# A change to a kernel

A Trainium2 kernel in Tile. Each change is traced through the code before it is run; then its result is given, and at the end why.

## The inputs

From the reference program:

~~~python
D_MODEL = 1024
BATCH = 1
SEQ = 512
DEPTH = 2
N_MIXERS = 2
N_A = (DEPTH + 1) // 2
N_B = DEPTH // 2
MLA_HEADS = 16
MLA_Q_RANK = 512
MLA_KV_RANK = 256
MLA_NOPE = 64
MLA_ROPE = 32
MLA_V = 64
MLA_IN = MLA_Q_RANK + MLA_KV_RANK + MLA_ROPE
DSA_HEADS = 16
DSA_KV_HEADS = 4
DSA_GROUP = DSA_HEADS // DSA_KV_HEADS
DSA_HEAD_DIM = 64
IDX_HEADS = 8
IDX_DIM = 64
TOPK_MAX = 256
DSA_IN = (DSA_HEADS * DSA_HEAD_DIM + 2 * DSA_KV_HEADS * DSA_HEAD_DIM
          + IDX_HEADS * IDX_DIM + IDX_DIM + IDX_HEADS)
MEM_LEN = 256
XA_HEADS = 4
XA_HEAD_DIM = D_MODEL // XA_HEADS
FFN_HIDDEN = -(-8 * D_MODEL // (3 * 256)) * 256
REL_BUCKETS = 32
REL_MAX_DIST = 128
Q_BLOCK = 128
ROPE_BASE = 10000.0
LN_EPS = 1e-5
RMS_EPS = 1e-6
ALPHA = (2 * DEPTH) ** 0.25
BETA = (8 * DEPTH) ** -0.25
kernel_name = "hybrid_mla_dsa_deepnorm_block"
gather_rows = jax.vmap(lambda table, idx: table[idx])
_drawn_inputs = setup_inputs
def setup_inputs(seed: int = 0) -> dict:
    key = jax.random.key(seed)
    ks = jax.random.split(key, 24)
    f32 = jnp.float32
    def w(k, shape, fan_in, scale=1.0):
        return jax.random.normal(k, shape, f32) * (fan_in ** -0.5) * scale
    x = jax.random.normal(ks[0], (BATCH, SEQ, D_MODEL), f32)
    mem = jax.random.normal(ks[1], (BATCH, MEM_LEN, D_MODEL), f32)
    offset = jax.random.randint(ks[2], (BATCH, 1), 0, 1024, dtype=jnp.int32)
    positions = (offset + jnp.arange(SEQ, dtype=jnp.int32)[None, :]).astype(jnp.int32)
    rel_bias = jax.random.normal(ks[3], (REL_BUCKETS, DSA_HEADS), f32) * 0.5
    return {
        "x": x,
        "mem": mem,
        "positions": positions,
        "rel_bias": rel_bias,
        "mla_w_in": w(ks[4], (N_A, D_MODEL, MLA_IN), D_MODEL),
        "mla_q_norm": 1.0 + 0.01 * jax.random.normal(ks[5], (N_A, MLA_Q_RANK), f32),
        "mla_w_uq": w(ks[6], (N_A, MLA_Q_RANK, MLA_HEADS * (MLA_NOPE + MLA_ROPE)), MLA_Q_RANK),
        "mla_kv_norm": 1.0 + 0.01 * jax.random.normal(ks[7], (N_A, MLA_KV_RANK), f32),
        "mla_w_ukv": w(ks[8], (N_A, MLA_KV_RANK, MLA_HEADS * (MLA_NOPE + MLA_V)), MLA_KV_RANK),
        "mla_w_o": w(ks[9], (N_A, MLA_HEADS * MLA_V, D_MODEL), MLA_HEADS * MLA_V, BETA),
        "dsa_w_in": w(ks[10], (N_B, D_MODEL, DSA_IN), D_MODEL),
        "dsa_w_o": w(ks[11], (N_B, DSA_HEADS * DSA_HEAD_DIM, D_MODEL), DSA_HEADS * DSA_HEAD_DIM, BETA),
        "xa_w_q": w(ks[12], (DEPTH, D_MODEL, D_MODEL), D_MODEL),
        "xa_w_kv": w(ks[13], (DEPTH, D_MODEL, 2 * D_MODEL), D_MODEL),
        "xa_w_o": w(ks[14], (DEPTH, D_MODEL, D_MODEL), D_MODEL, BETA),
        "ffn_w_in": w(ks[15], (DEPTH, D_MODEL, 2 * FFN_HIDDEN), D_MODEL),
        "ffn_w_down": w(ks[16], (DEPTH, FFN_HIDDEN, D_MODEL), FFN_HIDDEN, BETA),
        "ln_g": 1.0 + 0.01 * jax.random.normal(ks[17], (DEPTH, 3, D_MODEL), f32),
        "ln_b": 0.01 * jax.random.normal(ks[18], (DEPTH, 3, D_MODEL), f32),
    }
def setup_inputs(seed=0):
    import zlib
    import numpy as np
    out = dict(_drawn_inputs(seed))
    spreads = {}
    factors = {'mla_q_norm': 8.0, 'mla_kv_norm': 8.0}
    for name, (base, spread) in spreads.items():
        noise = np.random.default_rng([zlib.crc32(name.encode()), seed]).standard_normal(out[name].shape)
        drawn = base * np.exp(spread * noise) if base else spread * noise
        out[name] = __import__('jax').numpy.asarray(drawn.astype(out[name].dtype))
    for name, factor in factors.items():
        out[name] = (out[name] * factor).astype(out[name].dtype)
    return out
~~~

## The kernel

This version passes the check below. Parts that the changes do not touch are left out, as marked.

~~~python
import math
from contextlib import ExitStack
import numpy as np
import concourse.bass as bass
import concourse.tile as tile
from concourse import mybir
from concourse.masks import make_identity
from concourse._compat import with_exitstack
F32 = mybir.dt.float32
FR = mybir.dt.float32r
I32 = mybir.dt.int32
AF = mybir.ActivationFunctionType
ALU = mybir.AluOpType
AX = mybir.AxisListType
PSUM = bass.MemoryType.PSUM
DRAM = bass.MemoryType.DRAM
P = 128
S = 512
D = 1024
NT = S // P
NK = D // P
MEM = 256
FFN = 2816
NJ = FFN // P
FFN_GROUPS = ((0, 4), (4, 8), (8, 12), (12, 16), (16, 22))
NG = len(FFN_GROUPS) - 1
FS = FFN_GROUPS[NG][0] * P
ALPHA = 4.0 ** 0.25
LN_EPS = 1e-5
RMS_EPS = 1e-6
BIG = 2.0 ** 100
TOPK = 128
GW = 640
WARM = 8
INV_FREQ = [1.0, 0.5623413324356079, 0.3162277638912201, 0.17782793939113617,
# ... lines 36 to 38 left out
BUCKET_LO = [0, 1, 2, 3, 4, 5, 6, 7, 8, 9, 10, 11, 12, 13, 14, 15, 16, 19, 21, 24, 27, 31, 35, 40,
# ... lines 40 to 48 left out
    lo = np.array(BUCKET_LO, np.float32)
    hi = np.concatenate([lo[1:], [np.float32(3e38)]])
    lo[0] = -3e38
# ... lines 52 to 54 left out
    oh = ((d[None] >= lo[:, None]) & (d[None] < hi[:, None])).astype(np.float32)
    return c, oh
@with_exitstack
def tile_hybrid_mla_dsa_deepnorm_block(ctx: ExitStack, tc: tile.TileContext, A: dict, out: bass.AP):
    nc = tc.nc
    cp = ctx.enter_context(tc.tile_pool(name="cp", bufs=1))
    wp = ctx.enter_context(tc.tile_pool(name="wp", bufs=5))
    tp = ctx.enter_context(tc.tile_pool(name="tp", bufs=2))
    pp = ctx.enter_context(tc.tile_pool(name="pp", bufs=4, space=PSUM))
    dp = ctx.enter_context(tc.tile_pool(name="dp", bufs=1, space=DRAM))
    uid = [0]
    def nm(s):
        uid[0] += 1
        return f"{s}_{uid[0]}"
    def t2(dt=F32, shape=(P, 512)):
        return tp.tile(list(shape), dt, tag="t2", name=nm("t2"), bufs=37)
    def t8(dt=FR, shape=(P, 4, 512)):
        return tp.tile(list(shape), dt, tag="t8", name=nm("t8"), bufs=9)
    def small(n=1):
        return tp.tile([P, n], F32, tag="sm", name=nm("sm"), bufs=32)
    def bank(tag, shape=(P, 512)):
        return pp.tile(list(shape), F32, tag=tag, name=nm("ps"))
    def split(h, l, src, eng=None):
        nc.scalar.copy(h, src)
        (eng or nc.vector).tensor_tensor(l, src, h.bitcast(F32), op=ALU.subtract)
    def split_pe(h, l, ps):
        nc.scalar.copy(h, ps)
        nc.tensor.matmul(ps, identn, h, start=False, stop=True, skip_group_check=True)
        nc.scalar.copy(l, ps)
    def chunk(src, shape, eng=None):
        n = int(np.prod(shape[1:]))
        raw = wp.tile([P, 1024], F32, tag="raw", name=nm("raw"), bufs=4)
        nc.sync.dma_start(raw[:, :n], src)
        h = wp.tile([P, 1024], FR, tag="wh", name=nm("wh"))
        l = wp.tile([P, 1024], FR, tag="wl", name=nm("wl"))
        split(h[:, :n], l[:, :n], raw[:, :n], eng)
        if len(shape) == 2:
            return h[:, :n], l[:, :n]
        k = shape[1]
        return (h[:, :n].rearrange("p (k m) -> p k m", k=k), l[:, :n].rearrange("p (k m) -> p k m", k=k))
    def mm3(ps, st, mv, start, stop, more=False):
        nc.tensor.matmul(ps, st[0], mv[0], start=start, stop=False, skip_group_check=more)
        nc.tensor.matmul(ps, st[0], mv[1], start=False, stop=False, skip_group_check=more)
        nc.tensor.matmul(ps, st[1], mv[0], start=False, stop=stop, skip_group_check=more)
    ident = cp.tile([P, P], F32, name="ident")
    make_identity(nc, ident)
    warm = pp.tile([P, 512], F32, tag="b", name="warm")
    for _ in range(WARM):
        nc.tensor.matmul(warm[:, 0:P], ident, ident, start=True, stop=True)
    identr = cp.tile([P, P], FR, name="identr")
    nc.vector.tensor_copy(identr, ident)
    identn = cp.tile([P, P], FR, name="identn")
# ... lines 107 to 111 left out
    cst = cp.tile([P, 8], F32, name="cst")
    mhalf = cp.tile([P, 1], F32, name="mhalf")
    nc.gpsimd.memset(mhalf, -0.5)
    X = [None, None]
    def x_of(tt):
        return X[tt // 2][:, tt % 2]
    def load_x(src):
        for i in range(2):
            X[i] = t8(F32, (P, 2, D))
            nc.sync.dma_start(X[i], src[2 * P * i:2 * P * i + 2 * P, :].rearrange("(t p) d -> p t d", p=P))
    xsp = dp.tile([S, D], F32, name="xsp")
    scr = dp.tile([5, 16, P, GW], F32, name="scr")
    vscr = dp.tile([16, GW], F32, name="vscr")
    flag = cp.tile([1, 1], I32, name="flag")
    ones = cp.tile([P, 1], F32, name="ones")
    nc.gpsimd.memset(ones, 1.0)
    def hi_lo(src, rows, cols):
        res = []
        for op, arg in ((ALU.arith_shift_right, 16), (ALU.bitwise_and, 0xFFFF)):
            i_ = t2(I32)
            f_ = t2()
            nc.vector.tensor_scalar(i_[:rows, :cols], src, arg, None, op0=op)
            nc.vector.tensor_copy(f_[:rows, :cols], i_[:rows, :cols])
            res.append(f_)
        return res
    raw_x = [t8(F32) for _ in range(2)]
    raw_w = [wp.tile([P, 4, 256], F32, tag="raw", name=nm("raw"), bufs=4) for _ in range(2)]
# ... lines 139 to 147 left out
    NR, NC = 73, 7
    def general_bias():
# ... lines 150 to 170 left out
        with tc.If(r != 0):
            pk_, pq_ = t2(I32), tp.tile([P, NT], I32, tag="sm", name=nm("sm"), bufs=32)
# ... lines 173 to 216 left out
        for oh, (lo, hi) in zip(ohs, cols):
            nc.sync.dma_start(oh[0:32, 0:hi - lo], A["onehot"][:, lo:hi])
        yield
        for oh, (lo, hi) in zip(ohs, cols):
# ... lines 221 to 226 left out
    def bias_rows(h):
        dst = scr[0, h]
        nc.sync.dma_start(bass.AP(tensor=dst.tensor, offset=dst.offset, ap=[[GW + 1, P], [1, GW - 1]]),
                          vscr[h:h + 1, 0:GW - 1].broadcast_to((P, GW - 1)))
    def rstd_of(var, scale, eps):
        a = small()
        nc.gpsimd.tensor_scalar(a, var, scale, eps, op0=ALU.mult, op1=ALU.add)
        b = small()
        nc.gpsimd.tensor_tensor(b, a, mhalf, op=ALU.pow)
        return b
    def k_of(tiles, k):
        h, l = tiles[k // 4]
        return h[:, k % 4], l[:, k % 4]
    def load_ln(i, j):
        gb = t8(F32, (P, 2, D))
        nc.sync.dma_start(gb[:, 0], A["ln_g"][i, j:j + 1].broadcast_to((P, D)))
        nc.sync.dma_start(gb[:, 1], A["ln_b"][i, j:j + 1].broadcast_to((P, D)))
        return gb
    LASTS = (((0, 512), (512, 1024)), ((0, 704), (704, 1024)))
    TAIL = ((0, 256), (256, 512))
    class Norm:
        def __init__(self, gb, last=False, spill=False):
            self.gb, self.last, self.spill = gb, last, spill
            self.stats = {}
            self.XT = None if last else [(t8(), t8()) for _ in range(2)]
        def stat(self, tt, n, c0=0, c1=512):
            if tt not in self.stats:
                self.stats[tt] = small(24)
                self.ns = {**getattr(self, "ns", {}), tt: 0}
            i = self.ns[tt]
            self.ns[tt] += 1
            nc.vector.bn_stats(self.stats[tt][:, 6 * i:6 * i + 6], x_of(tt)[:, 512 * n + c0:512 * n + c1])
        def finish(self, tt):
# ... lines 260 to 288 left out
            if self.spill:
                nc.sync.dma_start(xsp[P * tt:P * tt + P, :], x_of(tt))
    def residual(ps, tt, n, first, c0=0, c1=512):
        x = x_of(tt)[:, 512 * n + c0:512 * n + c1]
        ps = ps[:, c0:c1]
        if first:
            nc.vector.scalar_tensor_tensor(x, x, ALPHA, ps, op0=ALU.mult, op1=ALU.add)
        else:
            nc.vector.tensor_tensor(x, x, ps, op=ALU.add)
    def out_proj(src, w, kc, norm, first):
        nk = 2 * kc
        for n in range(2):
            ws = [chunk(w(n, c), (P, 2, 512)) for c in range(kc)] if n else None
            if n == 0:
                ps = [bank("b") for _ in range(NT)]
                for c in range(kc):
                    wh, wl = chunk(w(n, c), (P, 2, 512))
                    for i in range(2):
                        k = 2 * c + i
                        sh, sl = src(k)
                        for tt in range(NT):
                            ts_ = slice(P * tt, P * tt + P)
                            mm3(ps[tt], (sh[:, ts_], sl[:, ts_]), (wh[:, i], wl[:, i]), k == 0, k == nk - 1)
                for tt in range(NT):
                    residual(ps[tt], tt, n, first)
                    if norm:
                        norm.stat(tt, n)
            else:
                for tt in range(NT):
                    ts_ = slice(P * tt, P * tt + P)
                    parts = TAIL if norm.last and tt == NT - 1 else ((0, 512),)
                    for c0, c1 in parts:
                        p1 = bank("b")
                        for k in range(nk):
                            sh, sl = src(k)
                            wh, wl = ws[k // 2]
                            mm3(p1[:, c0:c1], (sh[:, ts_], sl[:, ts_]), (wh[:, k % 2, c0:c1], wl[:, k % 2, c0:c1]), k == 0, k == nk - 1)
                        if tt and c0 == 0:
                            norm.finish(tt - 1)
                        residual(p1, tt, n, first, c0, c1)
                        norm.stat(tt, n, c0, c1)
                norm.finish(NT - 1)
    HALVES = ((0, 256), (256, 512))
    def proj(ps, w, XT, cols):
        for k in range(NK):
            xh, xl = k_of(XT, k)
            mm3(ps[:, cols[0]:cols[1]], (w[0][:, k], w[1][:, k]),
                (xh[:, cols[0]:cols[1]], xl[:, cols[0]:cols[1]]), k == 0, k == NK - 1)
    def proj_tiles(ws, XT, halves):
        pss = [bank("a") for _ in ws]
        if halves:
            for cols in HALVES:
                for ps, w in zip(pss, ws):
                    proj(ps, w, XT, cols)
        else:
            for ps, w in zip(pss, ws):
                proj(ps, w, XT, (0, 512))
        return pss
    class Softmax:
        def __init__(self, parts):
            self.parts = parts
            self.nb, self.sm = small(4), small(4)
        def exp(self, i, src, scale, in1=None):
            Sx, nb = self.parts[i], self.nb[:, i:i + 1]
            if in1 is not None:
                nc.vector.tensor_tensor_reduce(out=Sx, in0=src, in1=in1, op0=ALU.add, op1=ALU.min,
                                               scale=-scale, scalar=3e38, accum_out=nb)
                src, scale = Sx, -1.0
            else:
                nc.vector.tensor_reduce(nb, src, axis=AX.X, op=ALU.max)
                nc.vector.tensor_scalar(nb, nb, -scale, None, op0=ALU.mult)
            nc.scalar.activation(Sx, src, AF.Exp, bias=nb, scale=scale, accum_out=self.sm[:, i:i + 1])
        def bcast(self, dst):
            rc = small(4)
            nc.vector.reciprocal(rc, self.sm)
            nc.gpsimd.tensor_copy(dst, rc.unsqueeze(2).broadcast_to((P, 4, 64)))
            return self.parts
        def normalise(self):
            rc = small(4)
            nc.vector.reciprocal(rc, self.sm)
            for i, Sx in enumerate(self.parts):
                nc.vector.tensor_scalar(Sx, Sx, rc[:, i:i + 1], None, op0=ALU.mult)
            return self.parts
    def ts_of(tt):
        return slice(P * tt, P * tt + P)
    XT = [(t8(), t8()) for _ in range(2)]
# ... lines 375 to 377 left out
    def trig():
# ... lines 379 to 384 left out
        for _ in range(2):
# ... lines 386 to 390 left out
        MAGIC = 1.5 * 2.0 ** 23
# ... lines 392 to 410 left out
    TK, T0, T1 = t2(), t2(), t2()
# ... lines 412 to 414 left out
    for c in range(4):
        h, l = XT[c // 2]
        rx, rw = raw_x[c // 2], raw_w[c // 2]
        if c % 2 == 0:
            wh = wp.tile([P, 4, 256], FR, tag="wh", name=nm("wh"))
            wl = wp.tile([P, 4, 256], FR, tag="wl", name=nm("wl"))
        step = 1 if c == 0 else 2
# ... lines 422 to 443 left out
    steps = trig()
    def rms_t(ps, n, tt, g, dst):
        jk = t2()
        ss = small()
        nc.scalar.activation(jk[:, :n], ps[:, :n], AF.Square, accum_out=ss)
        rs = rstd_of(ss, 1.0 / n, RMS_EPS)
        cn = t2()
        nc.vector.scalar_tensor_tensor(cn[:, :n], ps[:, :n], rs, g, op0=ALU.mult, op1=ALU.mult)
        pt = bank("b", (P, 4, P))
        for k in range(n // P):
            nc.tensor.transpose(pt[:, k], cn[:, P * k:P * k + P], ident)
        ts_ = slice(P * tt, P * tt + P)
        split(dst[0][:, :, ts_], dst[1][:, :, ts_], pt[:, 0:n // P])
    MSC = 96.0 ** -0.5
    wts = {}
    V = {}
    OF = {}
# ... lines 461 to 469 left out
        ts_ = slice(P * kt, P * kt + P)
# ... lines 471 to 476 left out
        ps = bank("a")
# ... lines 478 to 506 left out
        pr, e = h // 2, h % 2
# ... lines 508 to 524 left out
        nc.vector.tensor_tensor(tq, pq, (T0, T1)[e], op=ALU.mult)
# ... lines 526 to 528 left out
    def mla_scores(h, q):
# ... lines 530 to 533 left out
        for qt in range(NT):
            n = P * (qt + 1)
            N = max(n, 256)
# ... lines 537 to 541 left out
    def mla_t(h, sx):
        pr, e = h // 2, h % 2
        if e == 0:
            OF[pr] = t2(), t2(F32, (P, 4, 2, 64))
        of, rb = OF[pr]
        Ss = sx.bcast(rb[:, :, e])
        PT = []
# ... lines 549 to 562 left out
        pr, e = h // 2, h % 2
        of, rb = OF[pr]
# ... lines 565 to 591 left out
    for h in range(16):
        PT = mla_t(h, Ss.pop(h))
# ... lines 594 to 606 left out
    def load_mem():
        m = []
        for c in range(2):
            raw = wp.tile([P, 4, 256], F32, tag="raw", name=nm("raw"), bufs=4)
            nc.sync.dma_start(raw, A["memT"][c])
            for i in range(2):
                h, l = t2(FR, (P, 2, 256)), t2(FR, (P, 2, 256))
                split(h, l, raw[:, 2 * i:2 * i + 2])
                m += [(h[:, 0], l[:, 0]), (h[:, 1], l[:, 1])]
        return m
    def xa_kv(i, hd, m):
        pk = bank("a", (P, 2, 256))
        for dt in range(2):
            wh, wl = chunk(A["xa_k"][i, 2 * hd + dt], (P, NK, P))
            for k in range(NK):
                mm3(pk[:, dt], (wh[:, k], wl[:, k]), m[k], k == 0, k == NK - 1)
        Kt = (t2(FR, (P, 2, 256)), t2(FR, (P, 2, 256)))
        split(Kt[0], Kt[1], pk)
        ws = [chunk(A["xa_v"][i, hd, c], (P, 4, 256)) for c in range(2)]
        pv = bank("a", (P, 2, 256))
        for mt in range(2):
            for k in range(NK):
                ms = slice(P * mt, P * mt + P)
                w = ws[k // 4]
                mm3(pv[:, mt], (m[k][0][:, ms], m[k][1][:, ms]), (w[0][:, k % 4], w[1][:, k % 4]), k == 0, k == NK - 1)
        Vt = (t2(FR, (P, 2, 256)), t2(FR, (P, 2, 256)))
        split(Vt[0], Vt[1], pv)
        return Kt, Vt
    def cross(i, XT, m, kv0):
        OT = []
        kvs = {0: kv0}
        def q_proj(hd):
            ws = [chunk(A["xa_q"][i, 2 * hd + dt], (P, NK, P)) for dt in range(2)]
            pq = proj_tiles(ws, XT, hd == 0)
            Q = []
            for dt in range(2):
                q = (t2(FR), t2(FR))
                split(q[0], q[1], pq[dt])
                Q.append(q)
            return Q
        def scores(hd, Q):
            Kt = kvs[hd][0]
            Sp = [t2(), t2()]
            sx = Softmax([Sp[qt // 2][:, 256 * (qt % 2):256 * (qt % 2) + 256] for qt in range(NT)])
            for qt in range(NT):
                ps = bank("b")
                ts_ = slice(P * qt, P * qt + P)
                for dt in range(2):
                    mm3(ps[:, 0:256], (Q[dt][0][:, ts_], Q[dt][1][:, ts_]), (Kt[0][:, dt], Kt[1][:, dt]), dt == 0, dt == 1)
                sx.exp(qt, ps[:, 0:256], 1.0 / 16.0)
            return sx
        def pv(hd, sx):
            Ss = sx.normalise()
            Vt = kvs[hd][1]
            PT = []
            for mb in range(2):
                pt = bank("a")
                for qt in range(NT):
                    nc.tensor.transpose(pt[:, P * qt:P * qt + P], Ss[qt][:, P * mb:P * mb + P], ident)
                p_ = (t2(FR), t2(FR))
                split(p_[0], p_[1], pt)
                PT.append(p_)
            for dt in range(2):
                po = bank("a")
                ds_ = slice(P * dt, P * dt + P)
                for mb in range(2):
                    mm3(po, (Vt[0][:, mb, ds_], Vt[1][:, mb, ds_]), PT[mb], mb == 0, mb == 1)
                o = (t2(FR), t2(FR))
                split(o[0], o[1], po)
                OT.append(o)
        Q = q_proj(0)
        for hd in range(4):
            Ss = scores(hd, Q)
            if hd < 3:
                Q = q_proj(hd + 1)
                kvs[hd + 1] = xa_kv(i, hd + 1, m)
            pv(hd, Ss)
        return OT
    def sp_operands(e, o):
        lo, hi = slice(0, 256), slice(256, 512)
        s12, s34 = t2(), t2()
        g = nc.gpsimd
        a11, oh, ol = t2(FR), t2(FR), t2(FR)
        split(a11[:, lo], a11[:, hi], e[:, lo])
        split(oh, ol, o)
        g.tensor_tensor(s12[:, lo], e[:, hi], o[:, hi], op=ALU.add)
        g.tensor_tensor(s12[:, hi], s12[:, lo], e[:, lo], op=ALU.subtract)
        g.tensor_tensor(s34[:, lo], e[:, lo], e[:, hi], op=ALU.subtract)
        g.tensor_tensor(s34[:, hi], o[:, lo], s12[:, hi], op=ALU.subtract)
        s12h, s12l, s34h, s34l = t2(FR), t2(FR), t2(FR), t2(FR)
        split(s12h, s12l, s12)
        split(s34h, s34l, s34)
        return {"A11": (a11[:, lo], a11[:, hi]), "A12": (oh[:, lo], ol[:, lo]), "A22": (oh[:, hi], ol[:, hi]),
                "S1": (s12h[:, lo], s12l[:, lo]), "S2": (s12h[:, hi], s12l[:, hi]),
                "S3": (s34h[:, lo], s34l[:, lo]), "S4": (s34h[:, hi], s34l[:, hi])}
    def sp_weights(src):
        r1, r2, r3 = t8(F32), t8(F32), t8(F32)
        nc.sync.dma_start(r1, src[:, 0:4])
        nc.sync.dma_start(r2, src[:, 4:8])
        def half(r, i):
            return r[:, 2 * i:2 * i + 2].rearrange("p a b -> p (a b)")
        B11, B12, B22, B21, T2, T3 = half(r1, 0), half(r1, 1), half(r2, 0), half(r2, 1), half(r3, 0), half(r3, 1)
        g = nc.gpsimd
        g.tensor_tensor(T3, B22, B12, op=ALU.subtract)
        g.tensor_tensor(B12, B12, B11, op=ALU.subtract)
        g.tensor_tensor(T2, B22, B12, op=ALU.subtract)
        return {"B11": B11, "T1": B12, "B22": B22, "B21": B21, "T2": T2, "T3": T3}
    def sp_steps(pairs, W, touched):
        c1, c2 = [bank("b"), bank("b")], [bank("b"), bank("b")]
        def radd(ps, tt, n):
            x = x_of(tt)[:, 512 * n:512 * n + 512]
            if (tt, n) in touched:
                nc.vector.tensor_tensor(x, x, ps, op=ALU.add)
            else:
                nc.vector.scalar_tensor_tensor(x, x, ALPHA, ps, op0=ALU.mult, op1=ALU.add)
                touched.add((tt, n))
        prods = (("A11", "B11", c1, True, (0, 0)), ("A12", "B21", c2, True, (0, 0)),
                 ("S2", "T2", c1, False, (0, 1)), ("S1", "T1", c2, True, (2, 1)),
                 ("S4", "B22", c2, False, (0, 1)), ("S3", "T3", c1, False, (2, 1)),
                 ("A22", "T4", c1, False, (2, 0)))
        for op, wn, ps, start, (t0, n) in prods:
            h = wp.tile([P, 1024], FR, tag="wh", name=nm("wh"))
            l = wp.tile([P, 1024], FR, tag="wl", name=nm("wl"))
            split(h, l, W[wn])
            if wn == "B21":
                nc.gpsimd.tensor_tensor(W["B21"], W["B21"], W["T2"], op=ALU.subtract)
                W["T4"] = W["B21"]
            yield
            for t in range(2):
                ts_ = slice(P * t, P * t + P)
                for i, pr in enumerate(pairs):
                    cs = slice(512 * i, 512 * i + 512)
                    mm3(ps[t], (pr[op][0][:, ts_], pr[op][1][:, ts_]), (h[:, cs], l[:, cs]),
                        start and i == 0, i == len(pairs) - 1, not start)
                radd(ps[t], t0 + t, n)
            yield
    def up_operands(XT):
        (b1h, b1l), (b2h, b2l) = XT
        lo, hi = slice(0, 256), slice(256, 512)
        ops = {"B11": [(b1h[:, k, lo], b1l[:, k, lo]) for k in range(4)],
               "B21": [(b2h[:, k, lo], b2l[:, k, lo]) for k in range(4)],
               "B22": [(b2h[:, k, hi], b2l[:, k, hi]) for k in range(4)],
               "T1": [], "T2": [], "T3": [], "T4": []}
        g = nc.gpsimd
        for kp in range(2):
            c1, c2 = slice(256 * kp, 256 * kp + 256), slice(512 + 256 * kp, 768 + 256 * kp)
            q = {n: t2(F32, (P, 2, 256)) for n in ("T1", "T2", "T3", "T4")}
            g.tensor_tensor(q["T1"], X[1][:, :, c1], X[0][:, :, c1], op=ALU.subtract)
            g.tensor_tensor(q["T3"], X[1][:, :, c2], X[1][:, :, c1], op=ALU.subtract)
            g.tensor_tensor(q["T2"], X[1][:, :, c2], q["T1"], op=ALU.subtract)
            g.tensor_tensor(q["T4"], X[0][:, :, c2], q["T2"], op=ALU.subtract)
            for n in ("T3", "T2", "T4", "T1"):
                pt = bank("b", (P, 2, 2, P))
                for k in range(2):
                    for tt in range(2):
                        nc.tensor.transpose(pt[:, k, tt], q[n][:, tt, P * k:P * k + P], ident)
                pt = pt.rearrange("p k t n -> p k (t n)")
                if n == "T1":
                    h, l = b1h[:, 2 * kp:2 * kp + 2, hi], b1l[:, 2 * kp:2 * kp + 2, hi]
                else:
                    h, l = t2(FR, (P, 2, 256)), t2(FR, (P, 2, 256))
                split(h, l, pt)
                ops[n] += [(h[:, k], l[:, k]) for k in range(2)]
        return ops
    def up_weights(src, W):
        r1, r2 = (wp.tile([P, 1024], F32, tag="raw", name=nm("raw"), bufs=4) for _ in range(2))
        lo, hi = slice(0, 512), slice(512, 1024)
        nc.sync.dma_start(r2, src[1])
        nc.sync.dma_start(r1, src[0])
        g = nc.gpsimd
        def km(a, c):
            return a[:, c].rearrange("p (k m) -> p k m", k=4)
        def both(r, names):
            h = wp.tile([P, 1024], FR, tag="wh", name=nm("wh"))
            l = wp.tile([P, 1024], FR, tag="wl", name=nm("wl"))
            split(h, l, r)
            for n, c in zip(names, (lo, hi)):
                W[n] = km(h, c), km(l, c)
        h, l = t2(FR), t2(FR)
        split(h, l, r2[:, hi])
        W["A22"] = km(h, lo), km(l, lo)
        g.tensor_tensor(r2[:, hi], r1[:, lo], r2[:, hi], op=ALU.add)
        g.tensor_tensor(r1[:, lo], r2[:, lo], r1[:, lo], op=ALU.subtract)
        yield
        both(r2, ("A11", "S1"))
        g.tensor_tensor(r2[:, lo], r2[:, hi], r2[:, lo], op=ALU.subtract)
        g.tensor_tensor(r2[:, hi], r1[:, hi], r2[:, lo], op=ALU.subtract)
        yield
        both(r2, ("S2", "S4"))
        yield
        both(r1, ("S3", "A12"))
        yield
    def up_block(W, prep, ops, steps):
        next(prep, None)
        pa, pc = bank("a"), bank("a")
        lo, hi = slice(0, 256), slice(256, 512)
        a, b, c = pa[:, lo], pc[:, hi], pc[:, lo]
        def prod(ps, w, x, start):
            for k in range(4):
                mm3(ps, (W[w][0][:, k], W[w][1][:, k]), ops[x][k], start and k == 0, k == 3, True)
        sg, t = t2(), t2()
        prod(a, "A11", "B11", True)
        nc.scalar.copy(sg[:, lo], a)
        prod(c, "S1", "T1", True)
        nc.scalar.copy(t[:, hi], c)
        next(steps, None)
        next(prep, None)
        prod(a, "S2", "T2", False)
        nc.scalar.copy(t[:, lo], a)
        prod(c, "S4", "B22", False)
        nc.vector.tensor_tensor(sg[:, hi], c, t[:, lo], op=ALU.add)
        next(steps, None)
        next(prep, None)
        prod(a, "S3", "T3", False)
        nc.vector.tensor_tensor(t[:, hi], a, t[:, hi], op=ALU.add)
        prod(b, "A12", "B21", True)
        nc.vector.tensor_tensor(sg[:, lo], b, sg[:, lo], op=ALU.add)
        next(steps, None)
        next(prep, None)
        nc.scalar.activation(sg, sg, AF.Silu)
        prod(a, "A22", "T4", False)
        nc.vector.tensor_tensor(sg[:, hi], t[:, hi], sg[:, hi], op=ALU.mult)
        nc.vector.tensor_tensor(sg[:, lo], a, sg[:, lo], op=ALU.mult)
        next(steps, None)
        return sg
    def ffn(i, XT, norm_of, between=None):
        touched = set()
        steps = iter(())
        def gate(pg, pu):
            sg = t2()
            nc.scalar.activation(sg, pg, AF.Silu)
            nc.vector.tensor_tensor(sg, pu, sg, op=ALU.mult)
            return sg
        def ahead(j):
            W = {}
            return W, up_weights(A["ffn_in"][i, j], W) if j < NJ else iter(())
        H = []
        for gi, (j0, j1) in enumerate(FFN_GROUPS):
            last = gi == len(FFN_GROUPS) - 1
            if between:
                next(between, None)
            pairs = []
            if not last:
                W = sp_weights(A["ffn_dg"][i, gi])
            for j in range(j0, j1, 2):
                if j == 0:
                    pss = proj_tiles([chunk(A["ffn_in"][i, jj, gu], (P, NK, P)) for jj in (j, j + 1) for gu in range(2)],
                                     XT, True)
                    W2, prep = ahead(2)
                    ops = up_operands(XT)
                    eo = [gate(pss[2 * jj], pss[2 * jj + 1]) for jj in range(2)]
                else:
                    eo = []
                    for jj in (j, j + 1):
                        now, (W2, prep) = (W2, prep), ahead(jj + 1)
                        for _ in now[1]:
                            pass
                        eo.append(up_block(now[0], prep, ops, steps))
                if last:
                    for sg in eo:
                        hh = (t2(FR), t2(FR))
                        split(hh[0], hh[1], sg)
                        H.append(hh)
                else:
                    pairs.append(sp_operands(*eo))
            if not last:
                steps = sp_steps(pairs, W, touched)
        norm = norm_of()
        out_proj(lambda k: H[k], lambda n, c: A["ffn_dl"][i, n, c], len(H) // 2, norm, False)
        return norm
    mem = load_mem()
    norm = Norm(load_ln(0, 0))
    out_proj(lambda k: OTs[k], lambda n, c: A["mla_o"][n, c], 4, norm, True)
    kv0 = xa_kv(0, 0, mem)
    OT = cross(0, norm.XT, mem, kv0)
    norm = Norm(load_ln(0, 1))
    out_proj(lambda k: OT[k], lambda n, c: A["xa_o"][0, n, c], 4, norm, True)
    norm = ffn(0, norm.XT, lambda: Norm(load_ln(0, 2), spill=True), general_bias())
    r = nc.values_load(flag[0:1, 0:1], engines=(mybir.EngineType.SP,), min_val=0, max_val=1)
    XT = norm.XT
    def stack_q(ps, QA, QB):
        nc.scalar.copy(QA[0:64], ps[0:64])
        nc.scalar.copy(QB[64:128], ps[64:128])
        nc.vector.tensor_tensor(QA[64:128], ps[0:64], QA[0:64].bitcast(F32), op=ALU.subtract)
        nc.vector.tensor_tensor(QB[0:64], ps[64:128], QB[64:128].bitcast(F32), op=ALU.subtract)
    def stack_q_pool(ps, QA, QB):
        f = t2()
        nc.scalar.copy(f, ps)
        nc.scalar.copy(QA[0:64], ps[0:64])
        nc.scalar.copy(QB[64:128], ps[64:128])
        nc.gpsimd.tensor_tensor(QA[64:128], f[0:64], QA[0:64].bitcast(F32), op=ALU.subtract)
        nc.gpsimd.tensor_tensor(QB[0:64], f[64:128], QB[64:128].bitcast(F32), op=ALU.subtract)
    wvs = [chunk(A["w_vi"][:, 264 * k0:264 * k1], (P, k1 - k0, 264)) for k0, k1 in ((0, 3), (3, 6), (6, 8))]
    VD = t8(FR, (P, 4, 4, P))
    wi = cp.tile([P, NT, 8], F32, name="wi")
    for tt in range(NT):
        pv = bank("a")
        ts_ = slice(P * tt, P * tt + P)
        for k in range(NK):
            xh, xl = k_of(XT, k)
            w = wvs[k // 3]
            mm3(pv[:, 0:264], (xh[:, ts_], xl[:, ts_]), (w[0][:, k % 3], w[1][:, k % 3]), k == 0, k == NK - 1)
        pv4 = pv[:, 0:256].rearrange("p (g d) -> p g d", g=4)
        split(VD[:, tt, :, 0:64], VD[:, tt, :, 64:128], pv4)
        nc.vector.tensor_scalar(wi[:, tt], pv[:, 256:264], 8.0 ** -0.5, None, op0=ALU.mult)
    (pk,) = proj_tiles([chunk(A["w_ki"], (P, NK, P))], XT, False)
    KIA, KIB = t2(FR), t2(FR)
    split(KIA, KIB, pk)
    masks = [None] + [t2() for _ in range(1, NT)]
    for j in range(4):
        (pq,) = proj_tiles([chunk(A["w_qi"][j], (P, NK, P))], XT, False)
        qi = (t2(FR), t2(FR))
        stack_q(pq, qi[0], qi[1])
        for qt in range(1, NT):
            n = P * (qt + 1)
            ts_ = slice(P * qt, P * qt + P)
            acc = masks[qt]
            for e in range(2):
# ... lines 925 to 942 left out
    MK = t8()
    nc.vector.tensor_copy(MK[:, 0, 0:256], mk0f[:, 0:256])
    masks[0] = MK[:, 0]
    def topk(qt, its):
        n = P * (qt + 1)
        acc = masks[qt]
        for it in its:
            m8 = tp.tile([P, 8], F32, tag="m8", name=nm("m8"), bufs=4)
            nc.vector.max(out=m8, in_=acc[:, :n])
            nc.vector.match_replace(out=acc[:, :n], in_to_replace=m8, in_values=acc[:, :n], imm_value=-3e38)
        if its[-1] < TOPK // 8 - 1:
            return
        mk = MK[:, qt]
        nc.vector.tensor_scalar(mk[:, :n], acc[:, :n], -2e38, -BIG, op0=ALU.is_gt, op1=ALU.mult)
        masks[qt] = mk
    todo = [(qt, [i]) for qt in range(1, NT) for i in range(TOPK // 8)]
    NTK, NTI = 5, 1
    KA, KB = [], []
    for j in range(2):
        for _ in range(2):
# ... lines 963 to 975 left out
    Q = []
    for j in range(8):
        for _ in range(min(NTK, len(todo))):
# ... lines 979 to 989 left out
    def dsa_scores(qt, g):
        n = P * (qt + 1)
        N = max(n, 256)
        ts_ = slice(P * qt, P * qt + P)
# ... lines 994 to 1005 left out
    def dsa_t(qt, g, sx):
        rb = t2(F32, (P, 4, 64))
        Ss = sx.bcast(rb)
        PT = []
# ... lines 1010 to 1020 left out
    def dsa_pv(qt, g, rb, PT):
        ts_ = slice(P * qt, P * qt + P)
# ... lines 1023 to 1028 left out
        OF = t2(F32, (P, 2, P))
# ... lines 1030 to 1041 left out
    LA = 12
    Ss, PT = {}, {}
    def run_s(i):
        if i < 16:
            Ss[i] = dsa_scores(*items[i])
    def run_t(i):
        PT[i] = dsa_t(*items[i], Ss.pop(i))
# ... lines 1049 to 1057 left out
        for _ in range(NTI):
# ... lines 1059 to 1065 left out
    OT = cross(1, norm.XT, mem, kv0)
# ... lines 1067 to 1069 left out
def _fm(w):
    k, m = w.shape
    return w.reshape(k // P, P, m // P, P).transpose(2, 1, 0, 3).reshape(m // P, P, k)
def _tm(w, kk, n):
    k, m = w.shape
    return w.reshape(k // (P * kk), kk, P, m // n, n).transpose(3, 0, 2, 1, 4).reshape(m // n, k // (P * kk), P, kk * n)
def _quarters(w):
    w = w.reshape(NG, 2, 2, P, 2, 512)
    q = [w[:, :, a, :, b].transpose(0, 2, 1, 3) for a, b in ((0, 0), (0, 1), (1, 1), (1, 0))]
    return np.concatenate(q, 2)
def layout(inputs):
    I = {k: np.asarray(v) for k, v in inputs.items()}
# ... lines 1082 to 1127 left out
def kernel(**inputs):
# ... lines 1129 to 1133 left out
    A = {k: nc.dram_tensor(f"in_{k}_dram", v.shape, mybir.dt.from_np(v.dtype), kind="ExternalInput").ap()
         for k, v in f.items()}
    out = nc.dram_tensor("out_0_dram", (S, D), F32, kind="ExternalOutput").ap()
# ... lines 1137 to 1141 left out
~~~

## The check

Each version is built for the chip and then run in the instruction-level simulator with its race detector on. The run must end, and the outputs must be finite and agree with the reference within bounds. A version can fail by a data race, a semaphore race, a deadlock, NaN or inf, wrong values, a read of memory that it has not written, or a refusal by the build. The simulator fills memory that was never written with NaN and refuses most reads of bytes that still belong to an earlier tile. Tile gives a tile its slot at its first write; tiles of one tag take their slots in the order in which the code first writes them, while other ready work may be reordered; a deadlock over slots is found when the kernel is built.

## Change 1, to the kernel above

~~~diff
--- before.py
+++ after.py
@@ -682,23 +682,33 @@
                 kvs[hd + 1] = xa_kv(i, hd + 1, m)
             pv(hd, Ss)
         return OT
-    def sp_operands(e, o):
+    def sp_operands(e, o, ops):
         lo, hi = slice(0, 256), slice(256, 512)
-        s12, s34 = t2(), t2()
         g = nc.gpsimd
         a11, oh, ol = t2(FR), t2(FR), t2(FR)
         split(a11[:, lo], a11[:, hi], e[:, lo])
         split(oh, ol, o)
+        ops.update(A11=(a11[:, lo], a11[:, hi]), A12=(oh[:, lo], ol[:, lo]), A22=(oh[:, hi], ol[:, hi]))
+        yield
+        s12, s34 = t2(), t2()
         g.tensor_tensor(s12[:, lo], e[:, hi], o[:, hi], op=ALU.add)
         g.tensor_tensor(s12[:, hi], s12[:, lo], e[:, lo], op=ALU.subtract)
         g.tensor_tensor(s34[:, lo], e[:, lo], e[:, hi], op=ALU.subtract)
         g.tensor_tensor(s34[:, hi], o[:, lo], s12[:, hi], op=ALU.subtract)
+        yield
         s12h, s12l, s34h, s34l = t2(FR), t2(FR), t2(FR), t2(FR)
         split(s12h, s12l, s12)
         split(s34h, s34l, s34)
-        return {"A11": (a11[:, lo], a11[:, hi]), "A12": (oh[:, lo], ol[:, lo]), "A22": (oh[:, hi], ol[:, hi]),
-                "S1": (s12h[:, lo], s12l[:, lo]), "S2": (s12h[:, hi], s12l[:, hi]),
-                "S3": (s34h[:, lo], s34l[:, lo]), "S4": (s34h[:, hi], s34l[:, hi])}
+        ops.update(S1=(s12h[:, lo], s12l[:, lo]), S2=(s12h[:, hi], s12l[:, hi]),
+                   S3=(s34h[:, lo], s34l[:, lo]), S4=(s34h[:, hi], s34l[:, hi]))
+        yield
+    def h_operands(sgs):
+        for sg in sgs:
+            hh = (t2(FR), t2(FR))
+            split(hh[0], hh[1], sg)
+            H_of[0].append(hh)
+        yield
+    H_of = [None]
     def sp_weights(src):
         r1, r2, r3 = t8(F32), t8(F32), t8(F32)
         nc.sync.dma_start(r1, src[:, 0:4])
@@ -706,13 +716,19 @@
         def half(r, i):
             return r[:, 2 * i:2 * i + 2].rearrange("p a b -> p (a b)")
         B11, B12, B22, B21, T2, T3 = half(r1, 0), half(r1, 1), half(r2, 0), half(r2, 1), half(r3, 0), half(r3, 1)
-        g = nc.gpsimd
-        g.tensor_tensor(T3, B22, B12, op=ALU.subtract)
-        g.tensor_tensor(B12, B12, B11, op=ALU.subtract)
-        g.tensor_tensor(T2, B22, B12, op=ALU.subtract)
-        return {"B11": B11, "T1": B12, "B22": B22, "B21": B21, "T2": T2, "T3": T3}
+        def sums():
+            g = nc.gpsimd
+            g.tensor_tensor(T3, B22, B12, op=ALU.subtract)
+            yield
+            g.tensor_tensor(B12, B12, B11, op=ALU.subtract)
+            yield
+            g.tensor_tensor(T2, B22, B12, op=ALU.subtract)
+            yield
+            g.tensor_tensor(B21, B21, T2, op=ALU.subtract)
+            yield
+        return {"B11": B11, "T1": B12, "B22": B22, "B21": B21, "T2": T2, "T3": T3, "T4": B21}, sums()
     def sp_steps(pairs, W, touched):
-        c1, c2 = [bank("b"), bank("b")], [bank("b"), bank("b")]
+        cs_ = {}
         def radd(ps, tt, n):
             x = x_of(tt)[:, 512 * n:512 * n + 512]
             if (tt, n) in touched:
@@ -720,26 +736,29 @@
             else:
                 nc.vector.scalar_tensor_tensor(x, x, ALPHA, ps, op0=ALU.mult, op1=ALU.add)
                 touched.add((tt, n))
-        prods = (("A11", "B11", c1, True, (0, 0)), ("A12", "B21", c2, True, (0, 0)),
-                 ("S2", "T2", c1, False, (0, 1)), ("S1", "T1", c2, True, (2, 1)),
-                 ("S4", "B22", c2, False, (0, 1)), ("S3", "T3", c1, False, (2, 1)),
-                 ("A22", "T4", c1, False, (2, 0)))
-        for op, wn, ps, start, (t0, n) in prods:
-            h = wp.tile([P, 1024], FR, tag="wh", name=nm("wh"))
-            l = wp.tile([P, 1024], FR, tag="wl", name=nm("wl"))
-            split(h, l, W[wn])
-            if wn == "B21":
-                nc.gpsimd.tensor_tensor(W["B21"], W["B21"], W["T2"], op=ALU.subtract)
-                W["T4"] = W["B21"]
-            yield
-            for t in range(2):
-                ts_ = slice(P * t, P * t + P)
-                for i, pr in enumerate(pairs):
-                    cs = slice(512 * i, 512 * i + 512)
-                    mm3(ps[t], (pr[op][0][:, ts_], pr[op][1][:, ts_]), (h[:, cs], l[:, cs]),
-                        start and i == 0, i == len(pairs) - 1, not start)
-                radd(ps[t], t0 + t, n)
-            yield
+        def step(op, wn, c, start, t0, n):
+            hl = []
+            def weights():
+                h = wp.tile([P, 1024], FR, tag="wh", name=nm("wh"))
+                l = wp.tile([P, 1024], FR, tag="wl", name=nm("wl"))
+                split(h, l, W[wn])
+                hl.append((h, l))
+            def product():
+                if not cs_:
+                    cs_.update({q: [bank("b"), bank("b")] for q in (1, 2)})
+                h, l = hl[0]
+                for t in range(2):
+                    ts_ = slice(P * t, P * t + P)
+                    for i, pr in enumerate(pairs):
+                        cs = slice(512 * i, 512 * i + 512)
+                        mm3(cs_[c][t], (pr[op][0][:, ts_], pr[op][1][:, ts_]), (h[:, cs], l[:, cs]),
+                            start and i == 0, i == len(pairs) - 1, not start)
+                    radd(cs_[c][t], t0 + t, n)
+            return weights, product
+        return [step(*a) for a in (("A11", "B11", 1, True, 0, 0), ("A12", "B21", 2, True, 0, 0),
+                                   ("S2", "T2", 1, False, 0, 1), ("S1", "T1", 2, True, 2, 1),
+                                   ("S4", "B22", 2, False, 0, 1), ("S3", "T3", 1, False, 2, 1),
+                                   ("A22", "T4", 1, False, 2, 0))]
     def up_operands(XT):
         (b1h, b1l), (b2h, b2l) = XT
         lo, hi = slice(0, 256), slice(256, 512)
@@ -768,11 +787,14 @@
                 split(h, l, pt)
                 ops[n] += [(h[:, k], l[:, k]) for k in range(2)]
         return ops
-    def up_weights(src, W):
+    def up_loads(src):
         r1, r2 = (wp.tile([P, 1024], F32, tag="raw", name=nm("raw"), bufs=4) for _ in range(2))
-        lo, hi = slice(0, 512), slice(512, 1024)
         nc.sync.dma_start(r2, src[1])
         nc.sync.dma_start(r1, src[0])
+        return r1, r2
+    def up_weights(raws, W):
+        r1, r2 = raws
+        lo, hi = slice(0, 512), slice(512, 1024)
         g = nc.gpsimd
         def km(a, c):
             return a[:, c].rearrange("p (k m) -> p k m", k=4)
@@ -789,6 +811,7 @@
         g.tensor_tensor(r1[:, lo], r2[:, lo], r1[:, lo], op=ALU.subtract)
         yield
         both(r2, ("A11", "S1"))
+        yield
         g.tensor_tensor(r2[:, lo], r2[:, hi], r2[:, lo], op=ALU.subtract)
         g.tensor_tensor(r2[:, hi], r1[:, hi], r2[:, lo], op=ALU.subtract)
         yield
@@ -796,42 +819,10 @@
         yield
         both(r1, ("S3", "A12"))
         yield
-    def up_block(W, prep, ops, steps):
-        next(prep, None)
-        pa, pc = bank("a"), bank("a")
+    def ffn(i, XT, norm_of, between=iter(())):
+        touched = set()
+        H_of[0] = []
         lo, hi = slice(0, 256), slice(256, 512)
-        a, b, c = pa[:, lo], pc[:, hi], pc[:, lo]
-        def prod(ps, w, x, start):
-            for k in range(4):
-                mm3(ps, (W[w][0][:, k], W[w][1][:, k]), ops[x][k], start and k == 0, k == 3, True)
-        sg, t = t2(), t2()
-        prod(a, "A11", "B11", True)
-        nc.scalar.copy(sg[:, lo], a)
-        prod(c, "S1", "T1", True)
-        nc.scalar.copy(t[:, hi], c)
-        next(steps, None)
-        next(prep, None)
-        prod(a, "S2", "T2", False)
-        nc.scalar.copy(t[:, lo], a)
-        prod(c, "S4", "B22", False)
-        nc.vector.tensor_tensor(sg[:, hi], c, t[:, lo], op=ALU.add)
-        next(steps, None)
-        next(prep, None)
-        prod(a, "S3", "T3", False)
-        nc.vector.tensor_tensor(t[:, hi], a, t[:, hi], op=ALU.add)
-        prod(b, "A12", "B21", True)
-        nc.vector.tensor_tensor(sg[:, lo], b, sg[:, lo], op=ALU.add)
-        next(steps, None)
-        next(prep, None)
-        nc.scalar.activation(sg, sg, AF.Silu)
-        prod(a, "A22", "T4", False)
-        nc.vector.tensor_tensor(sg[:, hi], t[:, hi], sg[:, hi], op=ALU.mult)
-        nc.vector.tensor_tensor(sg[:, lo], a, sg[:, lo], op=ALU.mult)
-        next(steps, None)
-        return sg
-    def ffn(i, XT, norm_of, between=None):
-        touched = set()
-        steps = iter(())
         def gate(pg, pu):
             sg = t2()
             nc.scalar.activation(sg, pg, AF.Silu)
@@ -839,38 +830,97 @@
             return sg
         def ahead(j):
             W = {}
-            return W, up_weights(A["ffn_in"][i, j], W) if j < NJ else iter(())
-        H = []
-        for gi, (j0, j1) in enumerate(FFN_GROUPS):
-            last = gi == len(FFN_GROUPS) - 1
-            if between:
-                next(between, None)
-            pairs = []
-            if not last:
-                W = sp_weights(A["ffn_dg"][i, gi])
-            for j in range(j0, j1, 2):
-                if j == 0:
-                    pss = proj_tiles([chunk(A["ffn_in"][i, jj, gu], (P, NK, P)) for jj in (j, j + 1) for gu in range(2)],
-                                     XT, True)
-                    W2, prep = ahead(2)
-                    ops = up_operands(XT)
-                    eo = [gate(pss[2 * jj], pss[2 * jj + 1]) for jj in range(2)]
-                else:
-                    eo = []
-                    for jj in (j, j + 1):
-                        now, (W2, prep) = (W2, prep), ahead(jj + 1)
-                        for _ in now[1]:
-                            pass
-                        eo.append(up_block(now[0], prep, ops, steps))
-                if last:
-                    for sg in eo:
-                        hh = (t2(FR), t2(FR))
-                        split(hh[0], hh[1], sg)
-                        H.append(hh)
-                else:
-                    pairs.append(sp_operands(*eo))
-            if not last:
-                steps = sp_steps(pairs, W, touched)
+            return (W, up_weights(raws.pop(j), W)) if j < NJ else (W, iter(()))
+        raws = {}
+        for _ in range(2):
+            next(between, None)
+        pss = proj_tiles([chunk(A["ffn_in"][i, jj, gu], (P, NK, P)) for jj in (0, 1) for gu in range(2)], XT, True)
+        for j in (2, 3):
+            raws[j] = up_loads(A["ffn_in"][i, j])
+        ops = up_operands(XT)
+        next(between, None)
+        eo = [gate(pss[2 * jj], pss[2 * jj + 1]) for jj in range(2)]
+        W, prep = ahead(2)
+        for _ in prep:
+            pass
+        group = {j0: gi for gi, (j0, j1) in enumerate(FFN_GROUPS)}
+        queue, ready, pairs, post, sums = [], [], [], iter(()), iter(())
+        pairs = [{}]
+        post = sp_operands(*eo, pairs[0])
+        Wd, dsums = sp_weights(A["ffn_dg"][i, 0])
+        eo = []
+        next(between, None)
+        ordered = ExitStack()
+        ordered.enter_context(tc.manual_schedule(engines={mybir.EngineType.PE, mybir.EngineType.DVE,
+                                                          mybir.EngineType.Activation, mybir.EngineType.Pool}))
+        def weights():
+            if queue:
+                w, p = queue.pop(0)
+                w()
+                ready.append(p)
+        def product():
+            if ready:
+                ready.pop(0)()
+        for j in range(2, NJ):
+            first = False
+            if j in group:
+                gi, first = group[j], True
+                queue += sp_steps(pairs, Wd, touched)
+                sums, pairs = dsums, []
+                if gi < NG:
+                    Wd, dsums = sp_weights(A["ffn_dg"][i, gi])
+            if j + 2 < NJ:
+                raws[j + 2] = up_loads(A["ffn_in"][i, j + 2])
+            Wn, prep = ahead(j + 1)
+            pa, pc = bank("a"), bank("a")
+            a, b, c = pa[:, lo], pc[:, hi], pc[:, lo]
+            def prod(ps, w, x, start):
+                for k in range(4):
+                    mm3(ps, (W[w][0][:, k], W[w][1][:, k]), ops[x][k], start and k == 0, k == 3, True)
+            sg, t = t2(), t2()
+            next(prep, None)
+            next(sums, None)
+            prod(a, "A11", "B11", True)
+            nc.scalar.copy(sg[:, lo], a)
+            weights()
+            prod(c, "S1", "T1", True)
+            nc.scalar.copy(t[:, hi], c)
+            next(prep, None)
+            prod(a, "S2", "T2", False)
+            nc.scalar.copy(t[:, lo], a)
+            prod(c, "S4", "B22", False)
+            nc.vector.tensor_tensor(sg[:, hi], c, t[:, lo], op=ALU.add)
+            next(prep, None)
+            weights()
+            next(post, None)
+            product()
+            next(post, None)
+            if first:
+                next(sums, None)
+                next(sums, None)
+            prod(a, "S3", "T3", False)
+            nc.vector.tensor_tensor(t[:, hi], a, t[:, hi], op=ALU.add)
+            prod(b, "A12", "B21", True)
+            nc.vector.tensor_tensor(sg[:, lo], b, sg[:, lo], op=ALU.add)
+            next(prep, None)
+            nc.scalar.activation(sg, sg, AF.Silu)
+            prod(a, "A22", "T4", False)
+            nc.vector.tensor_tensor(sg[:, hi], t[:, hi], sg[:, hi], op=ALU.mult)
+            nc.vector.tensor_tensor(sg[:, lo], a, sg[:, lo], op=ALU.mult)
+            next(post, None)
+            product()
+            next(prep, None)
+            eo.append(sg)
+            W = Wn
+            if j >= FFN_GROUPS[NG][0]:
+                post, eo = h_operands(eo), []
+            elif j % 2:
+                pairs.append({})
+                post, eo = sp_operands(*eo, pairs[-1]), []
+        for _ in post:
+            pass
+        ordered.close()
+        H = H_of[0]
         norm = norm_of()
         out_proj(lambda k: H[k], lambda n, c: A["ffn_dl"][i, n, c], len(H) // 2, norm, False)
         return norm
~~~

### Trace

1. Hunks in order.
- `sp_operands` becomes a three-stage generator that fills a dict `ops`; tag t2, 9 tiles per pair.
- New `h_operands` splits `sg` into `H_of[0]`; tag t2.
- `sp_weights` moves the GpSimd sums into generator `sums()`, with a fourth stage `B21 = B21 - T2`; `"T4"` aliases `B21`; tag t8 (r1, r2, r3).
- `sp_steps` returns 7 (weights, product) closures; tags wh/wl, PSUM tag b (4 banks, requested at the first product).
- `up_loads` is split off; tag raw (bufs=4) is now loaded two blocks ahead.
- `up_weights` gains a yield after `both(r2, ("A11", "S1"))`.
- `up_block` is inlined in `ffn` under `tc.manual_schedule`; `next(between, None)` calls are regrouped; PSUM tag a.

2. Stages of `sums`. Stage 1 writes `T3`, stage 2 turns `B12` into T1, stage 3 writes `T2`, stage 4 does `B21 - T2`. The loop body holds `next(sums, None)` once before `prod(a, "A11", ...)` on every j, and twice more under `if first`. `sums` is empty for j=2,3. At j=4: `queue += sp_steps(pairs, Wd, touched)`, `sums = dsums` (group 0), then `Wd, dsums` are rebound to group 1. The closures keep group 0's dict as `W`.

3. Trip j=4 (first) in code order.
- sums stage 1 (T3).
- `weights()`: step 1, splits B11.
- second `weights()`: step 2, splits B21. Is B21 still the original? Stage 4 has not been traced, so yes.
- `product()`: step 1. Then sums stages 2 and 3 (T1, T2). End `product()`: step 2.

Trip j=5: stage 4 (T4); weights for step 3 (T2) and step 4 (T1); products 3, 4. Trip j=6: B22 and T3; products 5, 6. Trip j=7: T4, second `weights()` finds the queue empty; product 7. Each weight is read after its writer, and `T3` is formed before `B12` is overwritten. The queue is empty at j=8, 12, 16; group 3's steps run at j=16..19, inside `range(2, 22)`.

4. Are the pair dicts filled when products read them? `post` for pair 0 advances three times in j=2. At the end of j=3 `pairs.append({})` and a new `post`. `sp_steps` at j=4 holds that list, before `pairs = []` rebinds. In j=4: `next(post)` gives A11/A12/A22 before product 1 (A11); the third `next(post)` gives S1..S4 before product 2 (A12), and S2 is first needed at j=5. At j=16 the pair from j=15 completes the same way before `h_operands` replaces `post`. From j=17 `h_operands` runs one stage per trip and the trailing `for _ in post` covers j=21: 6 entries, kc=3, as before.

5. `prep` has five stages and five `next(prep, None)` per trip, so `Wn` is complete before `W = Wn`. Stage 3 overwrites r2 after stage 2 read it; Tile tracks that WAR. `ahead(22)` returns an empty iterator without popping `raws`.

6. PSUM accumulation flags. `prod(b, "A12", "B21", True)` clears the bits of bank `pc` after `c` was last accumulated and read; the order of products on `pa`/`pc` is unchanged. Tag b is held by `cs_` for four trips, and no printed line in the loop takes another b bank. Group g+1's first products take the banks after step 7's `radd` of group g, earlier on VectorE. No cycle here.

7. Tag raw, bufs=4. At j=2 the live set is raws[3] and raws[4], since raws[2] was consumed before the loop. At j=3 raws[5] waits for raws[3], whose last readers were traced in j=2. Four slots suffice. At entry raws[2] and raws[3] wait on the four `chunk` raws, whose splits need only wh/wl. Closed by trace order.

8. Tag wh (bufs=5; wl alike). Label block j's tiles P (A11, S1), Q (S2, S4), R (S3, A12). Trip j=5, entry: P5, Q5, R5 live. First weights w1: 4. Stage 2 P6 is written after the readers of P5 are traced: 4. Q5 is read out. w2: R5, w1, P6, w2 = 4. Product frees w1. R5 read out. Q6: P6, w2, Q6. Product frees w2, then R6. Peak 4 of 5; every wait points to an earlier instruction in program order.

9. Tag t8, bufs=9. Live through the loop: `X[0]`, `X[1]`, and XT's 4 tiles, read by `ops["B11"]`, `ops["B21"]`, `ops["B22"]`, `ops["T1"]` until j=21. That leaves 3 slots. Group 0's r1, r2 are written by DMA before the loop, r3 at j=4 stage 1: 9 in use. At j=4 the DMAs of group 1's r1, r2 are traced before r3(g0)'s first write. Tiles of one tag are first written in the order the code writes them: r1(g0), r2(g0), r1(g1), r2(g1), r3(g0).

10. Following step 9, which corrects its count of 9 at r3(g0). After r1(g0), r2(g0): 8 slots. r1(g1) takes the ninth. r2(g1) needs a release, and so does r3(g0) after it: two releases.
- r1(g0) holds B11 and B12. Its readers include stage 1, `g.tensor_tensor(T3, B22, B12, ...)`, which is the first write of r3(g0). It cannot be released before r3(g0) has a slot.
- r2(g0) holds B22, also read by stage 1, and B21, whose stage 4 reads `T2` in r3(g0).
- X and XT are held to the end of the loop; later blocks and `radd` follow on the same engines.
- r1(g1) is read only from j=8, by a stage that writes r3(g1), later still in the tag's order.

Is any other t8 tile live that could be freed? The `gb` tile of the previous norm is already counted as released, so it adds nothing beyond the nine. In the passing code each `sp_weights` wrote r1, r2, r3 together, so r3(g) came before r1(g+1), and r1(g+1), r2(g+1) merely waited for group g's splits and GpSimd subtractions. That order is gone. r2(g1) waits for a slot that only r3(g0)'s write can lead to, and r3(g0) waits behind r2(g1): a cycle on every schedule.

11. Could `ops` need fewer XT tiles? b1h, b1l carry B11 and T1; b2h, b2l carry B21 and B22. All four are read in every trip, so the count of 6 fixed slots stands. `general_bias` and `finish` are partly left out; any t8 use there only adds load.

12. Remaining places. Tag t2 at the third stage of `post` in j=4: 12 for `ops` (T2, T3, T4, two halves, hi/lo), pair 0 holds 7, pair 1 holds 3+2+4, plus sg, t, A22 tiles for W and Wn (4): about 34 of 37, with `general_bias` tiles unseen; a possible second slot cycle, not shown. `between` now advances 4 times instead of 5; its stage count is left out. A refusal by `tc.manual_schedule` cannot be established from the printed lines. All GpSimd operands are in SBUF.

13. Weighing. The data flow of sums, weights and products checks out. The t8 cycle of step 10 is certain given the first-write order of a tag and is met at j=4 of layer 0's `ffn`, at build time, before any value is compared. A t2 shortage would be the same class; a refusal of `manual_schedule` is only possible. The forecast is a slot deadlock found by the build.

Verdict before the run: it deadlocks (chance of passing: 10 in 100).

### Result

The version deadlocked.

~~~text
DeadlockException: Deadlock detected!
Tile t8_1115_8391 (needed by I-8394, InstDMACopy from kernel.py::715) is waiting for a slot of tag 't8' of pool 'tp' (bufs=9); all of that tag's slots are held by t8_1061_4855, t8_1062_4856, t8_1114_8390, t8_656_2520, t8_657_2522, t8_934_4126, t8_935_4127, t8_936_4128, t8_937_4129.
Tile raw_1149_8581 (needed by I-8582, InstDMACopy from kernel.py::792) is waiting for a slot of tag 'raw' of pool 'wp' (bufs=4); all of that tag's slots are held by raw_1100_8269, raw_1101_8270, raw_1117_8395, raw_1118_8396.
If the tiles on a line above must be live at the same time, raise bufs= for their tag or give some of them another tag.
  line 1187, in kernel: with tile.TileContext(nc) as tc:
~~~

## Trying a fix

Step 10 found this. t8_1115 is r2(g1), blocked at line 715; t8_1061 and t8_1062 are group 0's r1 and r2, t8_1114 is r1(g1), and the other six are X and XT. raw_1149 waits behind the stalled j=4 readers. The loads of group 1 must follow r3(g0)'s first write.

~~~diff
--- before.py
+++ after.py
@@ -868,6 +868,4 @@
                 queue += sp_steps(pairs, Wd, touched)
                 sums, pairs = dsums, []
-                if gi < NG:
-                    Wd, dsums = sp_weights(A["ffn_dg"][i, gi])
             if j + 2 < NJ:
                 raws[j + 2] = up_loads(A["ffn_in"][i, j + 2])
@@ -893,4 +891,6 @@
             next(prep, None)
             weights()
+            if j > 4 and j + 2 in group:
+                Wd, dsums = sp_weights(A["ffn_dg"][i, gi])
             next(post, None)
             product()
~~~

Groups 1 to 3 now load at j=6, 10 and 14, after the T3 split: the earlier r1 and r3 have no reader left, and the next r3 takes the earlier r2's slot after T4's split at j=7, 11 or 15. Every t8 wait points backward. The old dicts stay in the closures. The t2 count peaks near 35 of 37 at j=6, so an unseen live tile of general_bias could still deadlock; its shortened run of calls is another risk. Chance of passing: 75 in 100.

The patched version passed the check.

The patched version passed, though it was not run on a chip. The run confirms that the slot cycle is gone; both hunks were tested together. The patch cures the fault for the check. It gives up two of the four trips of prefetch; a call in j=5 would also follow `r3`'s first write. "The t2 count peaks near 35 of 37 at j=6": in code order it is 33 there. The `general_bias` risk rested on left-out lines.

## Why change 1 failed

The description of the check gives the rule: a tile takes its slot at its first write, and tiles of one tag are first written in code order. Before the change, `sp_weights` itself wrote `T3`, so each group's `r3` had its slot before the next group's loads asked for theirs. Those loads then waited for splits and GpSimd subtractions that could still run.

On a chip. The build stops while the instructions are being ordered, so no program exists and nothing reaches a chip.

The trace in hindsight. Steps 9 and 10 decided it: step 9 gave the six fixed t8 slots and the order of first writes, and step 10 found the cycle in that order. Step 9's count of "9 in use" at group 0's `r3` is false, because group 1's `r1` takes the ninth slot first; step 10 corrects it. Step 12's t2 count of about 34 at the third stage of `post` in j=4 is also false. In code order it is 28, because by then `product()` has read the A11 tile of both pairs, `t` and the two A22 tiles of `W` have had their last reads, and s12 has its last read before s34h and s34l are written. Step 12 rested on left-out lines for `general_bias` and on what `tc.manual_schedule` accepts. The patched version keeps the same t2 tiles, the four advances of `between` and the manual schedule, so those doubts close for the check. The raw wait in the message does not overturn step 7: the patched version keeps `bufs=4` and the same raw loads.

To carry over. When a change defers a tile's first write into a generator stage, list the first writes of that tag in code order and count slots against `bufs`. A prefetch traced ahead of the deferred write can take the slot that the write needs, while that write is itself a reader of the tiles that must be released.
